# A change to a kernel

A Trainium2 kernel in Tile. Each change is traced through the code before it is run; then its result is given, and at the end why.

## The inputs

From the reference program:

~~~python
D_MODEL = 1024
BATCH = 1
SEQ = 256
DEPTH = 2
BRANCH_WIDTH = D_MODEL // 2
N_BRANCHES = 3
A_HEAD_DIM = 64
A_HEADS = BRANCH_WIDTH // A_HEAD_DIM
IDX_HEADS = 4
IDX_DIM = 64
INDEX_TOPK = 256
B_HEAD_DIM = 64
B_HEADS = BRANCH_WIDTH // B_HEAD_DIM
C_HEAD_DIM = 128
C_HEADS = BRANCH_WIDTH // C_HEAD_DIM
CONV_WIDTH = 4
DELTA_CHUNK = 64
Q_BLOCK = 128
ROPE_THETA = 500000.0
ROT_DIM = A_HEAD_DIM // 4
FFN_DIM = 2 * D_MODEL
NORM_EPS = 1e-6
L2_EPS = 1e-6
IN_SIZES = (
    A_HEADS * A_HEAD_DIM,
    A_HEAD_DIM,
    A_HEAD_DIM,
    IDX_HEADS * IDX_DIM,
    IDX_DIM,
    IDX_HEADS,
    3 * BRANCH_WIDTH,
    B_HEADS,
    3 * BRANCH_WIDTH,
    BRANCH_WIDTH,
    C_HEADS,
    C_HEADS,
    N_BRANCHES * D_MODEL,
)
IN_DIM = 7636
kernel_name = 'hybrid_dsa_fox_gdn_macaron'
_drawn_inputs = setup_inputs
def setup_inputs(seed: int = 0) -> dict:
    key = jax.random.key(seed)
    ks = jax.random.split(key, 24)
    f32 = jnp.float32
    def nrm(k, shape, scale):
        return jax.random.normal(k, shape, f32) * scale
    def gain(k, shape):
        return 1.0 + 0.02 * jax.random.normal(k, shape, f32)
    dt = jnp.exp(jax.random.uniform(ks[10], (DEPTH, C_HEADS), f32, np.log(0.001), np.log(0.1)))
    return {
        'x': nrm(ks[0], (BATCH, SEQ, D_MODEL), 1.0),
        'ffn1_norm': gain(ks[1], (DEPTH, D_MODEL)),
        'ffn1_w_in': nrm(ks[2], (DEPTH, D_MODEL, 2 * FFN_DIM), D_MODEL ** -0.5),
        'ffn1_w_out': nrm(ks[3], (DEPTH, FFN_DIM, D_MODEL), FFN_DIM ** -0.5),
        'mix_norm': gain(ks[4], (DEPTH, D_MODEL)),
        'w_in': nrm(ks[5], (DEPTH, D_MODEL, IN_DIM), D_MODEL ** -0.5),
        'b_gate': nrm(ks[6], (DEPTH, N_BRANCHES * D_MODEL), 0.1),
        'b_forget': 3.0 + nrm(ks[7], (DEPTH, B_HEADS), 0.5),
        'conv_w': nrm(ks[8], (DEPTH, CONV_WIDTH, 3 * BRANCH_WIDTH), CONV_WIDTH ** -0.5),
        'a_log': jnp.log(jax.random.uniform(ks[9], (DEPTH, C_HEADS), f32, 1.0, 16.0)),
        'dt_bias': dt + jnp.log(-jnp.expm1(-dt)),
        'delta_norm': gain(ks[11], (DEPTH, C_HEAD_DIM)),
        'w_branch_a': nrm(ks[12], (DEPTH, BRANCH_WIDTH, D_MODEL), BRANCH_WIDTH ** -0.5),
        'w_branch_b': nrm(ks[13], (DEPTH, BRANCH_WIDTH, D_MODEL), BRANCH_WIDTH ** -0.5),
        'w_branch_c': nrm(ks[14], (DEPTH, BRANCH_WIDTH, D_MODEL), BRANCH_WIDTH ** -0.5),
        'w_out': nrm(ks[15], (DEPTH, D_MODEL, D_MODEL), D_MODEL ** -0.5),
        'ffn2_norm': gain(ks[16], (DEPTH, D_MODEL)),
        'ffn2_w_in': nrm(ks[17], (DEPTH, D_MODEL, 2 * FFN_DIM), D_MODEL ** -0.5),
        'ffn2_w_out': nrm(ks[18], (DEPTH, FFN_DIM, D_MODEL), FFN_DIM ** -0.5),
        'final_norm': gain(ks[19], (D_MODEL,)),
    }
def setup_inputs(seed=0):
    import zlib
    import numpy as np
    out = dict(_drawn_inputs(seed))
    spreads = {}
    factors = {'ffn1_norm': 2.71, 'delta_norm': 5.07, 'ffn2_norm': 4.522, 'final_norm': 2.841}
    for name, (base, spread) in spreads.items():
        noise = np.random.default_rng([zlib.crc32(name.encode()), seed]).standard_normal(out[name].shape)
        drawn = base * np.exp(spread * noise) if base else spread * noise
        out[name] = jnp.asarray(drawn.astype(out[name].dtype))
    for name, factor in factors.items():
        out[name] = (out[name] * factor).astype(out[name].dtype)
    return out
~~~

## The kernel

This version passes the check below. Parts that the changes do not touch are left out, as marked.

~~~python
from contextlib import ExitStack
import numpy as np
import concourse.bass as bass
import concourse.tile as tile
from concourse import mybir
from concourse._compat import with_exitstack
F32 = mybir.dt.float32
F32R = mybir.dt.float32r
AF = mybir.ActivationFunctionType
OP = mybir.AluOpType
AX = mybir.AxisListType
P = 128
D = 1024
T = 256
KD = D // P
DEPTH = 2
FFN = 2 * D
BW = D // 2
CD = 128
EPS = 1e-6
L2_EPS = 1e-6
NEG = -1e30
GONE = -3e38
TOPK = T // 4
UK = 2
UN = 512
SCOLS = 468
S_IQ, S_IK, S_AK, S_AV, S_IW, S_BF, S_CB, S_CA = 0, 256, 320, 384, 448, 452, 460, 464
LEVELS = (16,)
C_ID, C_TRI, C_MASK, C_MASKT, C_LVL = 0, 128, 384, 640, 768
C_ROPE = C_LVL + 128 * len(LEVELS)
C_SEL = C_ROPE + 32
C_D16 = C_SEL + 10
C_O16 = C_D16 + 128
C_E16 = C_O16 + 128
N_CONST = C_E16 + 16
P_NORM, P_CONV = 0, 24
N_PAR = 72
R_DN, R_ALOG, R_DT, R_BF = 0, 128, 132, 136
N_ROW = 144
LOG1P = [1.0 / (2 * i + 1) for i in range(9)]
CP = 0.6
CADD = 1
SEQ = (("g", 0), ("g", 1), ("b", 0), ("g", 2), ("b", 1), ("b", 2))
PACE = 0.6
OFF = 1000
EOFF = 1000
GD = 3.0
LIM = 3.0
class Engine:
    def __init__(self, emit, engine, fixed, per):
        self.emit, self.engine, self.fixed, self.per, self.t = emit, engine, fixed, per, 0.0
    def __getattr__(self, name):
        f = getattr(self.engine, name)
        def call(*args, **kw):
            aps = [a for a in (*args, *kw.values()) if hasattr(a, "shape")]
            n = max(int(np.prod(a.shape[1:])) for a in aps)
# ... lines 58 to 68 left out
class Emit:
# ... lines 70 to 77 left out
        self.V = Engine(self, nc.vector, 0.07, 0.00104)
        self.S = Engine(self, nc.scalar, 0.1, 0.00083)
        self.G = Engine(self, nc.gpsimd, 0.1, 0.0022)
        self.tasks = []
        self.raw, self.parts = {}, {}
        self.dma_i = self.split_i = self.used = 0
    def issue_dma(self):
        i = self.dma_i
        if i < len(self.units):
            ap, n = self.units[i]
            r = self.raw_pool.tile([P, UK, UN], F32, name=f"raw{i}", tag="raw")
            self.nc.sync.dma_start(r[:, :, :n], ap)
            self.raw[i] = r
            self.dma_i += 1
    def split(self):
# ... lines 93 to 97 left out
        hi = self.hl_pool.tile([P, UK, UN], F32R, name=f"hi{i}", tag="hi")
        lo = self.hl_pool.tile([P, UK, UN], F32R, name=f"lo{i}", tag="lo")
        with self.tc.high_priority(offset=OFF):
            self.S.activation(hi[:, :, :n], r[:, :, :n], AF.Copy)
            self.V.tensor_tensor(lo[:, :, :n], r[:, :, :n], hi.bitcast(F32)[:, :, :n], op=OP.subtract)
        self.parts[i] = (hi, lo)
        self.split_i += 1
        self.issue_dma()
    def next_unit(self):
        while self.split_i < min(self.used + self.n_hl, len(self.units)):
            self.split()
        self.used += 1
        return self.parts.pop(self.used - 1)
    def mm(self, out, lhsT, rhs, start=True, stop=True, cost=0.218):
        self.nc.tensor.matmul(out, lhsT, rhs, start=start, stop=stop, skip_group_check=True)
        self.t += cost
    def tr(self, out, in_, ident):
        self.nc.tensor.transpose(out, in_, ident)
        self.t += 0.11
    def add(self, gen, rank=0, pace=PACE):
        task = [self.t, gen, self.t, rank, pace]
        self.tasks.append(task)
        self.tasks.sort(key=lambda a: a[3])
        return task
    def run(self, gen):
        task = self.add(gen)
        self.step(task)
        return task
    def step(self, task):
        self.fin, self.chain, self.last = self.t, self.t, None
        try:
            d = next(task[1]) or 0.0
            task[2] = max(task[2], self.fin + 0.25) + d
            task[0] = self.t + task[4] * max(task[2] - self.t, 0.0)
        except StopIteration:
            self.tasks = [a for a in self.tasks if a is not task]
    def live(self, task):
        return any(a is task for a in self.tasks)
    def tick(self):
        for task in list(self.tasks):
            if max(self.V.t, self.S.t) > self.t + self.limit:
                return
            if task[0] <= self.t and self.live(task):
                self.step(task)
    def finish(self, task):
        while self.live(task):
            self.step(task)
    def finish_all(self):
        while self.tasks:
            self.step(min(self.tasks, key=lambda a: a[0]))
@with_exitstack
def trunk_kernel(ctx: ExitStack, tc: tile.TileContext, x, consts, par, rows, bgate, fnorm,
# ... lines 150 to 153 left out
    cp = ctx.enter_context(tc.tile_pool(name="cp", bufs=1))
    rawp = ctx.enter_context(tc.tile_pool(name="rawp", bufs=4))
    hlp = ctx.enter_context(tc.tile_pool(name="hlp", bufs=3))
    wk = ctx.enter_context(tc.tile_pool(name="wk", bufs=2))
    dp = ctx.enter_context(tc.tile_pool(name="dp", bufs=2, space=bass.MemoryType.DRAM))
    ps = ctx.enter_context(tc.tile_pool(name="ps", bufs=4, space=bass.MemoryType.PSUM))
    pa = ctx.enter_context(tc.tile_pool(name="pa", bufs=2, space=bass.MemoryType.PSUM))
    pc = ctx.enter_context(tc.tile_pool(name="pc", bufs=2, space=bass.MemoryType.PSUM))
# ... lines 162 to 178 left out
    E = Emit(tc, rawp, hlp, units, 4, 3)
    V, S, G = E.V, E.S, E.G
    xs = cp.tile([P, 2, D], F32, name="xs")
    for tb in range(2):
        nc.sync.dma_start(xs[:, tb, :], x[tb])
    cst = cp.tile([P, N_CONST], F32, name="cst")
    nc.scalar.dma_start(cst, consts)
    prm = cp.tile([P, DEPTH, N_PAR], F32, name="prm")
    nc.scalar.dma_start(prm, par)
    for _ in range(4):
        E.issue_dma()
    row = cp.tile([P, DEPTH, N_ROW], F32, name="row")
    nc.scalar.dma_start(row, bass.AP(tensor=rows.tensor, offset=rows.offset,
                                     ap=[[0, P], [N_ROW, DEPTH], [1, N_ROW]]))
    ident = cst[:, C_ID:C_ID + P]
    tri1 = cst[:, C_TRI:C_TRI + 2 * P]
    ones = cst[:, C_TRI + P:C_TRI + 2 * P]
    mask = cst[:, C_MASK:C_MASK + 2 * P]
    maskT = cst[:, C_MASKT:C_MASKT + P]
    mhalf = cp.tile([P, 8], F32, name="mhalf")
    V.memset(mhalf, -0.5)
    phalf = cp.tile([P, 8], F32, name="phalf")
    V.memset(phalf, 0.5)
    has_m = any(p == "m" for p, _ in phases)
    if has_m:
        ohr = cp.tile([P, 8], F32R, name="ohr")
        V.tensor_copy(ohr, cst[:, C_SEL + 2:C_SEL + 10])
    def k4(name, dt=F32):
        return wk.tile([P, 1024], dt, name=name, tag="k4", bufs=21)
    def ktiles(name, n):
        return [v3(k4(name, F32R), 4) for _ in range(n)]
    def kt(s, k, n=1):
        return s[k // 4][:, k % 4, :] if n == 1 else s[k // 4][:, k % 4:k % 4 + n, :]
    def kt32(s, k, n=1):
        a = s[k // 4].bitcast(F32)
        return a[:, k % 4, :] if n == 1 else a[:, k % 4:k % 4 + n, :]
    def v3(t, a):
        return t.rearrange("p (a b) -> p a b", a=a)
    def sumsq(ssq, n):
        for tb in range(2):
            sq = wk.tile([P, 512], F32, name="sq", tag="k2", bufs=6)
            S.activation(sq, xs[:, tb, n * 512:(n + 1) * 512], AF.Square,
                                 accum_out=ssq[:, tb, n:n + 1])
    def rms(ssq):
        r = wk.tile([P, 2], F32, name="rstd", tag="rstd", bufs=2)
        V.tensor_tensor(r, ssq[:, :, 0], ssq[:, :, 1], op=OP.add)
        V.tensor_scalar(r, r, 1.0 / D, EPS, op0=OP.mult, op1=OP.add)
        G.tensor_tensor(out=r, in0=r, in1=mhalf[:, :2], op=OP.pow)
        return r
    def x_half(nrm, n, xh, xl, ssq):
        sumsq(ssq, n)
        yield
        for j in range(2):
            pt = (pa if j else pc).tile([P, 2, T], F32, name="xt", tag="s")
# ... lines 233 to 236 left out
            for i in range(2):
# ... lines 238 to 240 left out
                V.scalar_tensor_tensor(kt(xl, k), pt[:, i, :], gain, kt32(xh, k),
                                               op0=OP.mult, op1=OP.subtract)
    def new_xt():
        xh, xl = ktiles("xh", 2), ktiles("xl", 2)
        ssq = wk.tile([P, 2, 2], F32, name="ssq", tag="ssq", bufs=2)
        return xh, xl, ssq
    def form_a(pt, sh, sl, ks, wh, wl, n, first, last):
        for tb in range(2):
            t0 = tb * P
            for i in range(UK):
                k = ks + i
                a, b = first and i == 0, last and i == UK - 1
                E.mm(pt[tb][:, :n], kt(sh, k)[:, t0:t0 + P], wh[:, i, :n], a, False, 0.216)
                E.mm(pt[tb][:, :n], kt(sh, k)[:, t0:t0 + P], wl[:, i, :n], False, False, 0.216)
                E.mm(pt[tb][:, :n], kt(sl, k)[:, t0:t0 + P], wh[:, i, :n], False, b, 0.216)
                E.tick()
    def form_b(pt, sh, sl, ks, wh, wl, first, last):
        for m in range(4):
            o = pt[m // 2][:, (m % 2) * T:(m % 2 + 1) * T]
            m0 = m * P
            for i in range(UK):
                k = ks + i
                a, b = first and i == 0 and m % 2 == 0, last and i == UK - 1
                E.mm(o, wh[:, i, m0:m0 + P], kt(sh, k), a, False, 0.109)
                E.mm(o, wh[:, i, m0:m0 + P], kt(sl, k), False, False, 0.109)
                E.mm(o, wl[:, i, m0:m0 + P], kt(sh, k), False, b, 0.109)
            E.tick()
    def banks(name):
        return [ps.tile([P, 512], F32, name=name, tag="mm") for _ in range(2)]
    def gemm(sh, sl, form, n=UN, need=()):
        pt = banks("pt")
        for u in range(KD // UK):
            wh, wl = E.next_unit()
            for uu, task in need:
                if uu == u:
                    E.finish(task)
            if form == "a":
                form_a(pt, sh, sl, u * UK, wh, wl, n, u == 0, u == KD // UK - 1)
            else:
                form_b(pt, sh, sl, u * UK, wh, wl, u == 0, u == KD // UK - 1)
        return pt
    def ffn_act(pt, c, rs, hh, hl):
        h = []
        for tb in range(2):
            th = wk.tile([P, T], F32, name="th", tag="k1", bufs=5)
            S.activation(th, pt[tb][:, :T], AF.Tanh, scale=rs[:, 2 + tb:3 + tb])
            a = wk.tile([P, T], F32, name="ha", tag="k1", bufs=5)
            V.scalar_tensor_tensor(a, th, 1.0, pt[tb][:, :T], op0=OP.add, op1=OP.mult)
            b = wk.tile([P, T], F32, name="hb", tag="k1", bufs=5)
# ... lines 290 to 292 left out
        tp = (pa if c % 2 else pc).tile([P, 2, T], F32, name="hT", tag="s")
# ... lines 294 to 296 left out
        S.activation(kt(hh, 2 * c, 2), tp, AF.Copy)
        V.tensor_tensor(kt(hl, 2 * c, 2), tp, kt32(hh, 2 * c, 2), op=OP.subtract)
    def norm_gain(i, l):
        return prm[:, l, P_NORM + 8 * i:P_NORM + 8 * (i + 1)]
    def next_norm(pi):
        if pi + 1 < len(phases):
            p, l = phases[pi + 1]
            return norm_gain({"f1": 0, "m": 1, "f2": 2}[p], l)
        return None
    def ffn(pi, st):
# ... lines 307 to 311 left out
        for c in range(8):
            need = [(0, tasks[0]), (2, tasks[1])] if c == 0 else ()
            pt = gemm(xh, xl, "a", need=need)
            if c == 0:
                r = rms(ssq)
                rs = wk.tile([P, 6], F32, name="rs", tag="rs")
# ... lines 318 to 325 left out
                wh, wl = E.next_unit()
                E.finish(htask[u])
                form_a(pt, hh, hl, u * UK, wh, wl, UN, u == 0, u == 7)
            for tb in range(2):
                xn = xs[:, tb, n * 512:(n + 1) * 512]
                V.scalar_tensor_tensor(xn, pt[tb], 0.5, xn, op0=OP.mult, op1=OP.add)
            if nxt is not None:
                ntasks.append(E.run(x_half(nxt, n, new[0], new[1], new[2])))
            else:
                sumsq(new[2], n)
        return (*new, ntasks)
    def k2(name):
        return wk.tile([P, 512], F32, name=name, tag="k2", bufs=6)
    def tiny(name, n, bufs=2):
        return wk.tile([P, n], F32, name=name, tag="t_" + name, bufs=bufs)
    def rows_bc(r, name):
        pt = pa.tile([P, 512], F32, name="bc", tag="s")
        for tb in range(2):
            E.tr(pt[:, tb * P:(tb + 1) * P], r[:, tb:tb + 1].to_broadcast([P, P]), ident)
        o = wk.tile([P, T], F32, name=name, tag=name, bufs=1)
        S.activation(o, pt[:, :T], AF.Copy)
        return o
    def conv_evac(pt, xpad, rbc):
        for j in range(2):
            V.tensor_tensor(xpad[:, 2 * j:2 * j + 2, 3:], v3(pt[j], 2),
                                    rbc[:, None, :].to_broadcast([P, 2, T]), op=OP.mult)
    def conv(xpad, cw, blk, fm):
        f = v3(fm, 4)
        for m in range(4):
            w = lambda i: cw[:, 4 * (blk + m) + i:4 * (blk + m) + i + 1]
            S.activation(f[:, m, :], xpad[:, m, 0:T], AF.Copy, scale=w(0))
            for i in range(1, 4):
# ... lines 358 to 360 left out
        for j in range(2):
            s = slice(j * 512, (j + 1) * 512)
            th = k2("cth")
            S.activation(th, fm[:, s], AF.Tanh)
            V.scalar_tensor_tensor(fm[:, s], th, 1.0, fm[:, s], op0=OP.add, op1=OP.mult)
            yield
    def gates_small(l, sm, gd):
        rw = row[:, l]
        bc = lambda a, b: rw[:, None, a:b].to_broadcast([P, 2, b - a])
        z = tiny("z", 24)
        zv = v3(z, 2)
        V.tensor_tensor(zv[:, :, :8], sm[:, :, S_BF:S_BF + 8], bc(R_BF, R_BF + 8), op=OP.add)
        V.tensor_tensor(zv[:, :, 8:], sm[:, :, S_CA:S_CA + 4], bc(R_DT, R_DT + 4), op=OP.add)
        V.tensor_scalar(zv[:, :, :8], zv[:, :, :8], -1.0, None, op0=OP.mult)
        e = tiny("e", 24)
        V.scalar_tensor_tensor(e, z, -1.0, z, op0=OP.mult, op1=OP.max)
        S.activation(e, e, AF.Exp, scale=-1.0)
        bt = gd["beta"] = tiny("beta", 8)
        S.activation(v3(bt, 2), sm[:, :, S_CB:S_CB + 4], AF.Tanh, scale=0.5)
        ea = tiny("ea", 4)
        S.activation(ea, rw[:, R_ALOG:R_ALOG + 4], AF.Exp)
        V.tensor_scalar(bt, bt, 1.0, 0.5, op0=OP.add, op1=OP.mult)
        s = tiny("s", 24)
        V.tensor_scalar(s, e, 2.0, None, op0=OP.add)
        V.reciprocal(s, s)
        V.tensor_tensor(s, s, e, op=OP.mult)
        s2 = tiny("s2", 24)
        V.tensor_tensor(s2, s, s, op=OP.mult)
        p = tiny("p", 24)
        V.tensor_scalar(p, s2, LOG1P[-1], None, op0=OP.mult)
        for c in LOG1P[-2:0:-1]:
            V.scalar_tensor_tensor(p, p, c, s2, op0=OP.add, op1=OP.mult)
        V.scalar_tensor_tensor(p, p, 1.0, s, op0=OP.add, op1=OP.mult)
        V.tensor_scalar(z, z, 0.0, None, op0=OP.max)
        V.scalar_tensor_tensor(p, p, 2.0, z, op0=OP.mult, op1=OP.add)
        pv = v3(p, 2)
        lf = gd["lf"] = tiny("lf", 256, 1)
        V.tensor_scalar(lf.rearrange("p (t a h) -> p t a h", t=2, a=16),
                                pv[:, :, None, :8].to_broadcast([P, 2, 16, 8]), -1.0, None, op0=OP.mult)
        g = tiny("g", 8)
        V.scalar_tensor_tensor(v3(g, 2), pv[:, :, 8:], -1.0, ea[:, None, :].to_broadcast([P, 2, 4]),
                                       op0=OP.mult, op1=OP.mult)
        yield GD
        pt = pc.tile([P, 512], F32, name="gc", tag="s")
        E.mm(pt[:, 0:8], tri1[:, :P], g, True, True)
        E.mm(pt[:, 8:12], ones, g[:, 0:4], False, True)
        gc, ngc = gd["gc"], gd["ngc"] = tiny("gc", 12), tiny("ngc", 8)
        V.tensor_copy(gc, pt[:, 0:12])
        V.tensor_scalar(ngc, gc[:, :8], -1.0, None, op0=OP.mult)
        eg = gd["eg"] = tiny("eg", 12)
        S.activation(eg, gc, AF.Exp)
        kd = gd["kdec"] = tiny("kdec", 4)
        V.tensor_tensor(kd, gc[:, 8:12], gc[:, 0:4], op=OP.subtract)
        S.activation(kd, kd, AF.Exp)
    def branch_c(l, qkv, gd, hh, hl, need):
# ... lines 416 to 418 left out
        q4, kk4, vv4 = v3(fq, 4), v3(fk, 4), v3(fv, 4)
        ssk = tiny("ssk", 8)
        eT = []
        for t in range(2):
            pt = pc.tile([P, 512], F32, name="gr", tag="s")
            for h in range(4):
                E.tr(pt[:, h * P:(h + 1) * P], gd["gc"][:, 4 * t + h:4 * t + h + 1].to_broadcast([P, P]), ident)
            e = k2("eT")
            V.tensor_tensor(v3(e, 4), v3(pt, 4), maskT[:, None, :].to_broadcast([P, 4, P]), op=OP.add)
            for h in range(4):
                c = 4 * t + h
# ... lines 430 to 432 left out
            yield
        nT, wT = k4("nT"), k4("wT")
        sc = tiny("sc", 8)
        junk = tiny("junk", P)
        for t in range(2):
            for hp in range(2):
                pt = pc.tile([P, 2, 2, P], F32, name="gq", tag="s")
# ... lines 440 to 447 left out
                                                   accum_out=ssk[:, c:c + 1])
                c = 4 * t + 2 * hp
                s = sc[:, c:c + 2]
                V.tensor_scalar(ssk[:, c:c + 2], ssk[:, c:c + 2], L2_EPS, None, op0=OP.add)
                V.reciprocal(s, ssk[:, c:c + 2])
                V.tensor_tensor(s, s, gd["beta"][:, c:c + 2], op=OP.mult)
                for i in range(2):
                    ee = eT[t][:, (2 * hp + i) * P:(2 * hp + i + 1) * P]
                    for j, dst in ((0, nT), (1, wT)):
                        V.scalar_tensor_tensor(dst[:, (c + i) * P:(c + i + 1) * P], pt[:, i, j, :],
                                                       sc[:, c + i:c + i + 1], ee, op0=OP.mult, op1=OP.mult)
                yield
        rk = tiny("rk", 8)
        G.tensor_tensor(out=rk, in0=ssk, in1=phalf, op=OP.pow)
        kdf = tiny("kdf", 4)
        V.tensor_tensor(kdf, gd["kdec"], sc[:, :4], op=OP.mult)
        aq = tiny("aq", 8)
        for t in range(2):
            pt = pc.tile([P, 512], F32, name="qt", tag="s")
            for h in range(4):
                E.tr(pt[:, h * P:(h + 1) * P], q4[:, h, t * P:(t + 1) * P], ident)
            for h in range(4):
                c = 4 * t + h
                S.activation(junk, pt[:, h * P:(h + 1) * P], AF.Square, accum_out=aq[:, c:c + 1])
            yield
        V.tensor_scalar(aq, aq, L2_EPS, CD * EPS, op0=OP.add, op1=OP.mult)
        rv, kd = k4("rv"), k2("kd")
        for t in range(2):
            pt = pc.tile([P, 512], F32, name="vt", tag="s")
            for h in range(4):
                E.tr(pt[:, h * P:(h + 1) * P], vv4[:, h, t * P:(t + 1) * P], ident)
            for h in range(4):
                c = 4 * t + h
                S.activation(rv[:, c * P:(c + 1) * P], pt[:, h * P:(h + 1) * P], AF.Copy,
                                     scale=rk[:, c:c + 1])
            yield
        pt = pc.tile([P, 512], F32, name="kt", tag="s")
        for h in range(4):
            E.tr(pt[:, h * P:(h + 1) * P], kk4[:, h, 0:P], ident)
        for h in range(4):
            S.activation(kd[:, h * P:(h + 1) * P], pt[:, h * P:(h + 1) * P], AF.Copy, scale=kdf[:, h:h + 1])
        yield
        Z, X, T1 = k4("Z"), k4("X"), k4("T1")
        half = lambda a, t: a[:, t * 512:(t + 1) * 512]
        nd, nb, zc = k4("nd"), [k4("nb") for _ in range(2)], tiny("zc", P, 1)
        for t in range(2):
            V.tensor_tensor(v3(half(nd, t), 4), v3(half(nT, t), 4),
                            cst[:, None, C_O16:C_O16 + P].to_broadcast([P, 4, P]), op=OP.mult)
        cp16 = tiny("cp16", P, 1)
        V.tensor_reduce(v3(cp16, 8), nd.rearrange("p (q k r) -> p q r k", q=8, k=8), axis=AX.X, op=OP.add)
        G.tensor_copy(v3(zc, 8), cst[:, None, C_E16:C_E16 + 16].to_broadcast([P, 8, 16]))
        dr = dp.tile([P, P], F32, name="dr", tag="dr")
        nc.sync.dma_start(dr, cp16)
        for i in range(2):
            nc.sync.dma_start(nb[i], bass.AP(tensor=dr.tensor, offset=dr.offset + i * 1024,
                                               ap=[[2048, 8], [0, 16], [1, 1024]]))
        yield 4.0
        zv = v3(zc, 8)
        tmp = tiny("ztmp", P, 1)
        for m in range(15):
            k = 15 - m
            G.tensor_tensor(out=v3(tmp, 8)[:, :, :k], in0=nb[m // 8].rearrange("p (m q r) -> p m q r", m=8, q=8)[:, m % 8, :, m + 1:],
                            in1=zv[:, :, m:m + 1].to_broadcast([P, 8, k]), op=OP.mult)
            G.tensor_tensor(out=zv[:, :, m + 1:], in0=zv[:, :, m + 1:], in1=v3(tmp, 8)[:, :, :k], op=OP.subtract)
            if m % 4 == 3:
                yield
        for t in range(2):
            V.tensor_tensor(half(Z, t).rearrange("p (q k r) -> p q k r", q=4, k=8),
                            zv[:, 4 * t:4 * t + 4, None, :].to_broadcast([P, 4, 8, 16]),
                            cst[:, None, C_D16:C_D16 + P].rearrange("p o (k r) -> p o k r", k=8).to_broadcast([P, 4, 8, 16]),
                            op=OP.mult)
            V.transpose(half(X, t), half(Z, t))
        for t in range(2):
            pt = pc.tile([P, 512], F32, name="t1", tag="s")
            for h in range(4):
                c = 4 * t + h
                E.mm(pt[:, h * P:(h + 1) * P], nT[:, c * P:(c + 1) * P], X[:, c * P:(c + 1) * P])
            V.tensor_tensor(v3(half(T1, t), 4), v3(pt, 4),
                            cst[:, None, C_LVL:C_LVL + P].to_broadcast([P, 4, P]), op=OP.mult)
            yield
        for t in range(2):
            pt = pc.tile([P, 512], F32, name="dz", tag="s")
            for h in range(4):
                c = 4 * t + h
                E.mm(pt[:, h * P:(h + 1) * P], T1[:, c * P:(c + 1) * P], Z[:, c * P:(c + 1) * P])
            V.tensor_tensor(half(Z, t), half(Z, t), pt, op=OP.subtract)
            V.transpose(half(X, t), half(Z, t))
            yield
        nv, xv, zv8, tv = v3(nT, 8), v3(X, 8), v3(Z, 8), v3(T1, 8)
        for b in (32, 64):
            tops = range(0, P, 2 * b)
            for src in range(2):
                for r0 in tops:
                    top, bot = slice(r0, r0 + b), slice(r0 + b, r0 + 2 * b)
                    pt = pc.tile([P, 512], F32, name="lv", tag="s")
# ... lines 543 to 553 left out
            if b == 32:
                pt = pc.tile([P, 512], F32, name="xz", tag="s")
# ... lines 556 to 559 left out
                yield
        vh, o = T1, X
        St = k2("St")
        def solve(t):
            pt = pc.tile([P, 512], F32, name="vh", tag="s")
            for h in range(4):
                c = 4 * t + h
                E.mm(pt[:, h * P:(h + 1) * P], Z[:, c * P:(c + 1) * P], rv[:, c * P:(c + 1) * P])
            S.activation(half(vh, t), pt, AF.Copy)
        def wv(t):
            pt = pc.tile([P, 512], F32, name="wv", tag="s")
            for h in range(4):
                c = 4 * t + h
                E.mm(pt[:, h * P:(h + 1) * P], wT[:, c * P:(c + 1) * P], vh[:, c * P:(c + 1) * P])
            return pt
        solve(0)
        yield
        pt = pc.tile([P, 512], F32, name="st", tag="s")
# ... lines 578 to 580 left out
        pt = wv(0)
        V.tensor_copy(half(o, 0), pt)
        yield
        pt = pc.tile([P, 512], F32, name="ks", tag="s")
        for h in range(4):
            E.mm(pt[:, h * P:(h + 1) * P], kk4[:, h, P:T], St[:, h * P:(h + 1) * P])
        eks = k2("eks")
        for h in range(4):
            S.activation(eks[:, h * P:(h + 1) * P], pt[:, h * P:(h + 1) * P], AF.Copy,
                                 scale=gd["eg"][:, 4 + h:5 + h])
        V.tensor_tensor(half(rv, 1), half(rv, 1), eks, op=OP.subtract)
        pt = pc.tile([P, 512], F32, name="qs", tag="s")
        for h in range(4):
# ... lines 594 to 600 left out
        pt = wv(1)
        V.tensor_tensor(half(o, 1), half(o, 1), pt, op=OP.add)
        so = tiny("so", 8)
        for c in range(8):
            S.activation(junk, o[:, c * P:(c + 1) * P], AF.Square, accum_out=so[:, c:c + 1])
        V.scalar_tensor_tensor(so, so, 1.0 / CD, aq, op0=OP.mult, op1=OP.add)
        G.tensor_tensor(out=so, in0=so, in1=mhalf, op=OP.pow)
# ... lines 608 to 612 left out
        for j in range(2):
            pt = pc.tile([P, 2, T], F32, name="yc", tag="s")
# ... lines 615 to 620 left out
            S.activation(kt(hh, 8 + 2 * j, 2), pt, AF.Copy)
            V.tensor_tensor(kt(hl, 8 + 2 * j, 2), pt, kt32(hh, 8 + 2 * j, 2), op=OP.subtract)
    def rope(t, n0, nh):
        for tb in range(2):
            v = t[:, tb, n0:n0 + 64 * nh].rearrange("p (h d) -> p h d", d=64)
            x1, x2 = v[:, :, 0:8], v[:, :, 8:16]
            c = cst[:, None, C_ROPE + 8 * tb:C_ROPE + 8 * tb + 8].to_broadcast([P, nh, 8])
            s = cst[:, None, C_ROPE + 16 + 8 * tb:C_ROPE + 24 + 8 * tb].to_broadcast([P, nh, 8])
            r = [tiny(f"rp{i}", 64).rearrange("p (h d) -> p h d", d=8)[:, :nh, :] for i in range(4)]
            for o, a, b in ((r[0], x1, c), (r[1], x2, s), (r[2], x2, c), (r[3], x1, s)):
                G.tensor_tensor(out=o, in0=a, in1=b, op=OP.mult)
            G.tensor_tensor(out=x1, in0=r[0], in1=r[1], op=OP.subtract)
            G.tensor_tensor(out=x2, in0=r[2], in1=r[3], op=OP.add)
    def softmax_pv(br, bias, score, pv, hh, hl):
# ... lines 635 to 637 left out
        def logits(j):
            b, p0, npair = jobs[j]
            n = P * (b + 1)
            L = k4("L")
            lv = L.rearrange("p (h s) -> p h s", s=n)
            nh = 2 * npair
            mx, rs = tiny("mx", 8, 3), tiny("rsum", 8, 3)
            pts = [pa.tile([P, npair, n], F32, name="lg", tag="s") for _ in range(2)]
            for i in range(npair):
                for g in range(2):
                    score(pts[g][:, i, :], rows[g], p0 + i, g, b, i == 0)
            for g in range(2):
                V.tensor_tensor(lv[:, g * npair:(g + 1) * npair, :], pts[g],
                                bias(b)[:, None, :].to_broadcast([P, npair, n]), op=OP.add)
            V.tensor_reduce(mx[:, :nh], lv, axis=AX.X, op=OP.max, negate=True)
            for h in range(nh):
# ... lines 654 to 659 left out
        def transposes(j):
            b, p0, npair = jobs[j]
            lv = pr.pop(j)
            ptt[j] = []
            for kb in range(b + 1):
                for h0 in range(0, 2 * npair, 4):
                    pt = pa.tile([P, 512], F32, name="pT", tag="s")
                    for h in range(4):
                        E.tr(pt[:, h * P:(h + 1) * P], lv[:, h0 + h, kb * P:(kb + 1) * P], ident)
                    o = k2("PT")
                    S.activation(o, pt, AF.Copy)
                    ptt[j].append(o)
        def values(j):
            b, p0, npair = jobs[j]
            pts = ptt.pop(j)
            pt = pa.tile([P, npair, P], F32, name="pv", tag="s")
# ... lines 676 to 697 left out
    def branch_a(sm, aq, hh, hl):
# ... lines 699 to 709 left out
        for tb in range(2):
            pt = pa.tile([P, 4, P], F32, name="ti", tag="s")
# ... lines 712 to 719 left out
        for b in range(2):
            n = P * (b + 1)
            r = k4("rel")
            for g in range(2):
                pt = pa.tile([P, 2, T], F32, name="ix", tag="s")
# ... lines 725 to 728 left out
            sc = wk.tile([P, T], F32, name="score", tag="k1", bufs=5)
# ... lines 730 to 743 left out
            bb = wk.tile([P, T], F32, name="selb", tag=f"selb{b}", bufs=1)
# ... lines 745 to 747 left out
            if b == 0:
                for tb in range(2):
                    pt = pa.tile([P, 4, P], F32, name="tq", tag="s")
# ... lines 751 to 753 left out
        def score(o, rr, p, g, b, first):
            E.mm(o, qv[rr, p, b * P:(b + 1) * P], iv[rr, 3, :P * (b + 1)], first, True, cost=0.217 * (b + 1))
        def pv(pt, rows, pe, po, p0, npair, kb, first, last):
            for rr, m in zip(rows, (pe, po)):
                E.mm(pt[rr].rearrange("p a b -> p (a b)"), sm[:, kb, S_AV:S_AV + 64], m, first, last,
                     cost=0.12 * npair)
        yield from softmax_pv(0, lambda b: bias[b][:, :P * (b + 1)], score, pv, hh, hl)
    def branch_b(gd, bq, bk, bv, hh, hl, after):
        E.finish(after)
        pt = pa.tile([P, 512], F32, name="cc", tag="s")
# ... lines 764 to 766 left out
        cr = wk.tile([P, T], F32R, name="cr", tag="cr", bufs=1)
        cq = wk.tile([P, T], F32R, name="cq", tag="cq", bufs=1)
        ct = wk.tile([P, T], F32, name="ct", tag="ct", bufs=1)
        V.tensor_copy(cq, pt[:, 0:T])
        V.tensor_scalar(ct, cq.bitcast(F32), cst[:, C_SEL:C_SEL + 1], None, op0=OP.mult)
        V.scalar_tensor_tensor(cr, pt[:, 0:T], cst[:, C_SEL + 1:C_SEL + 2], ct,
                                       op0=OP.mult, op1=OP.subtract)
        yield
        qv, kv, vv = v3(bq, 4), v3(bk, 4), v3(bv, 2)
        def score(o, rr, p, g, b, first):
            n = P * (b + 1)
            h = 2 * p + g
            E.mm(o, qv[rr, p, b * P:(b + 1) * P], kv[rr, p, :n], first, False, cost=0.217 * (b + 1))
            E.mm(o, ohr[rr, h:h + 1].to_broadcast([64, P]), cr[rr, :n], False, True, cost=0.109)
        def pv(pt, rows, pe, po, p0, npair, kb, first, last):
            for i in range(npair):
                for g, m in enumerate((pe, po)):
                    h = 2 * (p0 + i) + g
                    E.mm(pt[rows[g], i, :], vv[:, kb, 64 * h:64 * h + 64], m[:, i * P:(i + 1) * P],
                         first and i == 0, last, cost=0.135)
        yield from softmax_pv(1, lambda b: mask[:, P * (1 - b):], score, pv, hh, hl)
    def mixer(pi, st):
        xh, xl, ssq, tasks = st
# ... lines 790 to 792 left out
        cw = wk.tile([P, 48], F32, name="cw", tag="cw", bufs=1)
        S.mul(cw, prm[:, l, P_CONV:P_CONV + 48], 0.5)
        xpads = wk.tile([P, 2, 4, T + 3], F32, name="xpads", tag="mrg", bufs=1)
# ... lines 796 to 798 left out
        for c in range(3):
            pt = gemm(xh, xl, "b", need=[(0, tasks[0]), (2, tasks[1])] if c == 0 else ())
            if c == 0:
                r = rms(ssq)
                r8 = tiny("r8", 2)
                V.tensor_scalar(r8, r, 0.125, None, op0=OP.mult)
                rbc = rows_bc(r, "rbc")
                rbc8 = wk.tile([P, T], F32, name="rbc8", tag="rbc8", bufs=1)
                G.tensor_scalar(rbc8, rbc, 0.125, None, op0=OP.mult)
            xpad = xpads[:, c % 2]
            with tc.high_priority(offset=EOFF):
                conv_evac(pt, xpad, rbc)
                fm = k4("fm" + "qkv"[c])
            need.append(E.run(conv(xpad, cw, 4 * c, fm)))
            qkv.append(fm)
        pt = gemm(xh, xl, "a", n=SCOLS)
        sm = wk.tile([P, 2, SCOLS], F32, name="sm", tag="sm", bufs=1)
        with tc.high_priority(offset=EOFF):
            for tb in range(2):
                S.activation(sm[:, tb, :], pt[tb][:, :SCOLS], AF.Copy, scale=r[:, tb:tb + 1])
        need.append(E.run(gates_small(l, sm, gd)))
        if CADD == 0:
            tcc = E.add(branch_c(l, qkv, gd, hh, hl, need), -1, CP)
        pt = gemm(xh, xl, "a")
        aq = k4("aq")
        with tc.high_priority(offset=EOFF):
            for tb in range(2):
                S.activation(v3(aq, 2)[:, tb, :], pt[tb], AF.Copy, scale=r8[:, tb:tb + 1])
        if CADD == 1:
            tcc = E.add(branch_c(l, qkv, gd, hh, hl, need), -1, CP)
        ta = E.run(branch_a(sm, v3(aq, 2), hh, hl))
        if CADD == 2:
            tcc = E.add(branch_c(l, qkv, gd, hh, hl, need), -1, CP)
        pt = gemm(xh, xl, "a")
        zs = gd["zs"] = k4("zs")
        with tc.high_priority(offset=EOFF):
            for tb in range(2):
                z = zs[:, tb * 512:(tb + 1) * 512]
                S.activation(z, pt[tb], AF.Copy, scale=r[:, tb:tb + 1])
                th = k2("zth")
                S.activation(th, z, AF.Tanh, scale=0.5)
                V.scalar_tensor_tensor(z, th, 1.0, z, op0=OP.add, op1=OP.mult)
                dn = row[:, l, None, R_DN:R_DN + P].to_broadcast([P, 4, P])
                V.scalar_tensor_tensor(v3(z, 4), v3(z, 4), 0.5, dn, op0=OP.mult, op1=OP.mult)
        if CADD == 3:
            tcc = E.add(branch_c(l, qkv, gd, hh, hl, need), -1, CP)
        bqk = []
        for i in range(2):
            pt = gemm(xh, xl, "b")
            o = k4("bqk")
            with tc.high_priority(offset=EOFF):
                for j in range(2):
                    V.tensor_tensor(v3(o[:, j * 512:(j + 1) * 512], 2), v3(pt[j], 2),
                                            (rbc8, rbc)[i][:, None, :].to_broadcast([P, 2, T]), op=OP.mult)
            bqk.append(o)
        pt = gemm(xh, xl, "a")
        bv = k4("bv")
        with tc.high_priority(offset=EOFF):
            for tb in range(2):
                S.activation(v3(bv, 2)[:, tb, :], pt[tb], AF.Copy, scale=r[:, tb:tb + 1])
        tbb = E.add(branch_b(gd, bqk[0], bqk[1], bv, hh, hl, ta))
        m = wk.tile([P, 2, D], F32, name="mrg", tag="mrg", bufs=1)
        mt = []
        mh, ml = [None] * 2, [None] * 2
        def m_half(n):
            yield
            mh[n], ml[n] = ktiles("mh", 1)[0], ktiles("ml", 1)[0]
            for j in range(2):
                pt = (pa if j else pc).tile([P, 2, T], F32, name="mt", tag="s")
                for i in range(2):
                    k = 4 * n + 2 * j + i
                    for tb in range(2):
                        E.tr(pt[:, i, tb * P:(tb + 1) * P], m[:, tb, k * P:(k + 1) * P], ident)
                k = 4 * n + 2 * j
                S.activation(kt(mh, k, 2), pt, AF.Copy, scale=0.5)
                V.scalar_tensor_tensor(kt(ml, k, 2), pt, 0.5, kt32(mh, k, 2), op0=OP.mult, op1=OP.subtract)
        gates = [[], [], []]
        def gate(br):
            for n in range(2):
                bg = k2("bg")
                nc.sync.dma_start(bg, bass.AP(tensor=bgate.tensor,
                                                offset=bgate.offset + l * 3 * D + br * D + n * 512,
                                                ap=[[0, P], [1, 512]]))
                pt = gemm(xh, xl, "a")
                tt = wk.tile([P, 2, 512], F32, name="gate", tag="gate", bufs=4)
                with tc.high_priority(offset=EOFF):
                    for tb in range(2):
                        V.scalar_tensor_tensor(tt[:, tb, :], pt[tb], r[:, tb:tb + 1], bg, op0=OP.mult, op1=OP.add)
                        S.activation(tt[:, tb, :], tt[:, tb, :], AF.Tanh, scale=0.5)
                gates[br].append(tt)
        def branch(br):
            ts = gates[br]
            E.finish((ta, tbb, tcc)[br])
            for n in range(2):
                pt = banks("pbr")
                for u in range(2):
                    wh, wl = E.next_unit()
                    form_a(pt, hh, hl, 4 * br + UK * u, wh, wl, UN, u == 0, u == 1)
                with tc.high_priority(offset=EOFF):
                    for tb in range(2):
                        mm = m[:, tb, n * 512:(n + 1) * 512]
                        if br == 0:
                            V.scalar_tensor_tensor(mm, ts[n][:, tb, :], 1.0, pt[tb], op0=OP.add, op1=OP.mult)
                        else:
                            tmp = k2("mtmp")
                            V.scalar_tensor_tensor(tmp, ts[n][:, tb, :], 1.0, pt[tb], op0=OP.add, op1=OP.mult)
                            V.tensor_tensor(mm, mm, tmp, op=OP.add)
                if br == 2:
                    mt.append(E.run(m_half(n)))
        for kind, br in SEQ:
            (gate if kind == "g" else branch)(br)
        new = new_xt()
        po = [banks("pmo") for _ in range(2)]
# ... lines 912 to 921 left out
                    if n == 0:
                        ntasks = [E.run(x_half(nxt, 0, *new)) if nxt is not None else sumsq(new[2], 0)]
        ntasks.append(E.run(x_half(nxt, 1, *new)) if nxt is not None else sumsq(new[2], 1))
        return (*new, ntasks)
    first = new_xt()
    g0 = norm_gain({"f1": 0, "m": 1, "f2": 2}[phases[0][0]], phases[0][1])
    st = (*first, [E.run(x_half(g0, n, *first)) for n in range(2)])
    for pi, (p, l) in enumerate(phases):
        st = ffn(pi, st) if p != "m" else mixer(pi, st)
    E.finish_all()
    r = rms(st[2])
    for n in range(2):
        gf = wk.tile([P, 512], F32, name="gf", tag="k2", bufs=6)
        nc.sync.dma_start(gf, bass.AP(tensor=fnorm.tensor, offset=fnorm.offset + n * 512, ap=[[0, P], [1, 512]]))
        for tb in range(2):
            o = wk.tile([P, 512], F32, name="of", tag="k2", bufs=6)
            V.scalar_tensor_tensor(o, xs[:, tb, n * 512:(n + 1) * 512], r[:, tb:tb + 1], gf,
                                           op0=OP.mult, op1=OP.mult)
            (nc.sync if tb else nc.scalar).dma_start(out[tb, :, n * 512:(n + 1) * 512], o)
def pack(w, n=UN):
    lead = w.shape[:-2]
    k, c = w.shape[-2:]
    w = w.reshape(*lead, k // (UK * P), UK, P, c // n, n)
    a = len(lead)
    return np.ascontiguousarray(w.transpose(*range(a), a + 3, a, a + 2, a + 1, a + 4))
def pack_ffn_in(w):
    l, k, c = w.shape
    w = w.reshape(l, k, 2, 8, c // 16).transpose(0, 1, 3, 2, 4).reshape(l, k, c)
    return pack(w)
def shape_consts():
# ... lines 952 to 962 left out
    c[:, C_D16:C_D16 + P] = i[:, None] // 16 == i[None, :] // 16
    c[:, C_O16:C_O16 + P] = c[:, C_D16:C_D16 + P] - np.eye(P)
    c[:, C_E16:C_E16 + 16] = i[:, None] % 16 == i[None, :16]
    pos = np.arange(T, dtype=np.float32)
    inv = np.power(np.float32(500000.0), -np.arange(0, 16, 2, dtype=np.float32) / np.float32(16))
# ... lines 968 to 978 left out
def layout(inp):
# ... lines 980 to 983 left out
    par[:, :, P_CONV:] = a["conv_w"].reshape(DEPTH, 4, 12, P).transpose(3, 0, 2, 1).reshape(P, DEPTH, 48)
    rows = np.concatenate([a["delta_norm"], a["a_log"], a["dt_bias"], a["b_forget"]], axis=1)
    w = a["w_in"]
    o = np.cumsum([0, 512, 64, 64, 256, 64, 4, 1536, 8, 1536, 512, 4, 4, 3072])
    col = lambda i: w[:, :, o[i]:o[i + 1]]
    wms = pack(np.concatenate([col(3), col(4), col(1), col(2), col(5), col(7), col(10), col(11)], axis=2), SCOLS)[:, 0]
    wmx = pack(np.concatenate([col(8), col(0), col(6), col(9), col(12)], axis=2))
    wbr = np.stack([pack(a["w_branch_" + n]) for n in "abc"], axis=1)
    return {
        "x": a["x"].reshape(2, P, D), "consts": shape_consts(), "par": par, "rows": rows,
# ... lines 994 to 998 left out
def kernel(**inputs):
# ... lines 1000 to 1003 left out
    for name, v in layout(inputs).items():
        v = np.ascontiguousarray(v)
        arrays[f"in_{name}"] = v
        args[name] = nc.dram_tensor(f"in_{name}", v.shape, mybir.dt.from_np(v.dtype), kind="ExternalInput").ap()
    out = nc.dram_tensor("out_0", (2, P, D), F32, kind="ExternalOutput").ap()
# ... lines 1009 to 1013 left out
~~~

## The check

Each version is built for the chip and then run in the instruction-level simulator with its race detector on. The run must end, and the outputs must be finite and agree with the reference within bounds. A version can fail by a data race, a semaphore race, a deadlock, NaN or inf, wrong values, a read of memory that it has not written, or a refusal by the build. The simulator fills memory that was never written with NaN and refuses most reads of bytes that still belong to an earlier tile. Tile gives a tile its slot at its first write; tiles of one tag take their slots in the order in which the code first writes them, while other ready work may be reordered; a deadlock over slots is found when the kernel is built.

## Change 1, to the kernel above

~~~diff
--- before.py
+++ after.py
@@ -39,8 +39,11 @@
 R_DN, R_ALOG, R_DT, R_BF = 0, 128, 132, 136
 N_ROW = 144
 LOG1P = [1.0 / (2 * i + 1) for i in range(9)]
-CP = 0.6
-CADD = 1
+CP = 0.4
+K2 = 6
+K4 = 21
+GB = 2
+CADD = 3
 SEQ = (("g", 0), ("g", 1), ("b", 0), ("g", 2), ("b", 1), ("b", 2))
 PACE = 0.6
 OFF = 1000
@@ -204,7 +207,7 @@
         ohr = cp.tile([P, 8], F32R, name="ohr")
         V.tensor_copy(ohr, cst[:, C_SEL + 2:C_SEL + 10])
     def k4(name, dt=F32):
-        return wk.tile([P, 1024], dt, name=name, tag="k4", bufs=21)
+        return wk.tile([P, 1024], dt, name=name, tag="k4", bufs=K4)
     def ktiles(name, n):
         return [v3(k4(name, F32R), 4) for _ in range(n)]
     def kt(s, k, n=1):
@@ -216,7 +219,7 @@
         return t.rearrange("p (a b) -> p a b", a=a)
     def sumsq(ssq, n):
         for tb in range(2):
-            sq = wk.tile([P, 512], F32, name="sq", tag="k2", bufs=6)
+            sq = wk.tile([P, 512], F32, name="sq", tag="k2", bufs=K2)
             S.activation(sq, xs[:, tb, n * 512:(n + 1) * 512], AF.Square,
                                  accum_out=ssq[:, tb, n:n + 1])
     def rms(ssq):
@@ -335,7 +338,7 @@
                 sumsq(new[2], n)
         return (*new, ntasks)
     def k2(name):
-        return wk.tile([P, 512], F32, name=name, tag="k2", bufs=6)
+        return wk.tile([P, 512], F32, name=name, tag="k2", bufs=K2)
     def tiny(name, n, bufs=2):
         return wk.tile([P, n], F32, name=name, tag="t_" + name, bufs=bufs)
     def rows_bc(r, name):
@@ -457,6 +460,20 @@
                         V.scalar_tensor_tensor(dst[:, (c + i) * P:(c + i + 1) * P], pt[:, i, j, :],
                                                        sc[:, c + i:c + i + 1], ee, op0=OP.mult, op1=OP.mult)
                 yield
+        half = lambda a, t: a[:, t * 512:(t + 1) * 512]
+        nd, nb, zc = k4("nd"), [k4("nb") for _ in range(2)], tiny("zc", P, 1)
+        for t in range(2):
+            V.tensor_tensor(v3(half(nd, t), 4), v3(half(nT, t), 4),
+                            cst[:, None, C_O16:C_O16 + P].to_broadcast([P, 4, P]), op=OP.mult)
+        cp16 = tiny("cp16", P, 1)
+        V.tensor_reduce(v3(cp16, 8), nd.rearrange("p (q k r) -> p q r k", q=8, k=8), axis=AX.X, op=OP.add)
+        G.tensor_copy(v3(zc, 8), cst[:, None, C_E16:C_E16 + 16].to_broadcast([P, 8, 16]))
+        dr = dp.tile([P, P], F32, name="dr", tag="dr")
+        nc.sync.dma_start(dr, cp16)
+        for i in range(2):
+            nc.sync.dma_start(nb[i], bass.AP(tensor=dr.tensor, offset=dr.offset + i * 1024,
+                                               ap=[[2048, 8], [0, 16], [1, 1024]]))
+        yield
         rk = tiny("rk", 8)
         G.tensor_tensor(out=rk, in0=ssk, in1=phalf, op=OP.pow)
         kdf = tiny("kdf", 4)
@@ -487,21 +504,6 @@
         for h in range(4):
             S.activation(kd[:, h * P:(h + 1) * P], pt[:, h * P:(h + 1) * P], AF.Copy, scale=kdf[:, h:h + 1])
         yield
-        Z, X, T1 = k4("Z"), k4("X"), k4("T1")
-        half = lambda a, t: a[:, t * 512:(t + 1) * 512]
-        nd, nb, zc = k4("nd"), [k4("nb") for _ in range(2)], tiny("zc", P, 1)
-        for t in range(2):
-            V.tensor_tensor(v3(half(nd, t), 4), v3(half(nT, t), 4),
-                            cst[:, None, C_O16:C_O16 + P].to_broadcast([P, 4, P]), op=OP.mult)
-        cp16 = tiny("cp16", P, 1)
-        V.tensor_reduce(v3(cp16, 8), nd.rearrange("p (q k r) -> p q r k", q=8, k=8), axis=AX.X, op=OP.add)
-        G.tensor_copy(v3(zc, 8), cst[:, None, C_E16:C_E16 + 16].to_broadcast([P, 8, 16]))
-        dr = dp.tile([P, P], F32, name="dr", tag="dr")
-        nc.sync.dma_start(dr, cp16)
-        for i in range(2):
-            nc.sync.dma_start(nb[i], bass.AP(tensor=dr.tensor, offset=dr.offset + i * 1024,
-                                               ap=[[2048, 8], [0, 16], [1, 1024]]))
-        yield 4.0
         zv = v3(zc, 8)
         tmp = tiny("ztmp", P, 1)
         for m in range(15):
@@ -511,6 +513,7 @@
             G.tensor_tensor(out=zv[:, :, m + 1:], in0=zv[:, :, m + 1:], in1=v3(tmp, 8)[:, :, :k], op=OP.subtract)
             if m % 4 == 3:
                 yield
+        Z, X, T1 = k4("Z"), k4("X"), k4("T1")
         for t in range(2):
             V.tensor_tensor(half(Z, t).rearrange("p (q k r) -> p q k r", q=4, k=8),
                             zv[:, 4 * t:4 * t + 4, None, :].to_broadcast([P, 4, 8, 16]),
@@ -875,12 +878,12 @@
         gates = [[], [], []]
         def gate(br):
             for n in range(2):
-                bg = k2("bg")
+                bg = wk.tile([P, 512], F32, name="bg", tag="bg", bufs=2)
                 nc.sync.dma_start(bg, bass.AP(tensor=bgate.tensor,
                                                 offset=bgate.offset + l * 3 * D + br * D + n * 512,
                                                 ap=[[0, P], [1, 512]]))
                 pt = gemm(xh, xl, "a")
-                tt = wk.tile([P, 2, 512], F32, name="gate", tag="gate", bufs=4)
+                tt = wk.tile([P, 2, 512], F32, name="gate", tag="gate", bufs=GB)
                 with tc.high_priority(offset=EOFF):
                     for tb in range(2):
                         V.scalar_tensor_tensor(tt[:, tb, :], pt[tb], r[:, tb:tb + 1], bg, op0=OP.mult, op1=OP.add)
@@ -931,10 +934,10 @@
     E.finish_all()
     r = rms(st[2])
     for n in range(2):
-        gf = wk.tile([P, 512], F32, name="gf", tag="k2", bufs=6)
+        gf = wk.tile([P, 512], F32, name="gf", tag="k2", bufs=K2)
         nc.sync.dma_start(gf, bass.AP(tensor=fnorm.tensor, offset=fnorm.offset + n * 512, ap=[[0, P], [1, 512]]))
         for tb in range(2):
-            o = wk.tile([P, 512], F32, name="of", tag="k2", bufs=6)
+            o = wk.tile([P, 512], F32, name="of", tag="k2", bufs=K2)
             V.scalar_tensor_tensor(o, xs[:, tb, n * 512:(n + 1) * 512], r[:, tb:tb + 1], gf,
                                            op0=OP.mult, op1=OP.mult)
             (nc.sync if tb else nc.scalar).dma_start(out[tb, :, n * 512:(n + 1) * 512], o)
~~~

### Trace

1. The diff, hunk by hunk.
 - Constants: `CP` 0.6 to 0.4, `CADD` 1 to 3, new `K2 = 6`, `K4 = 21`, `GB = 2`. `SEQ` stands in the context, unaltered.
 - `k4`, `sumsq`, `k2`, `gf` and `of` take `bufs` from `K4` and `K2`; tags "k4" and "k2".
 - `branch_c`: the block with `half`, `nd`, `nb`, `zc`, `cp16`, `dr` and the three DMAs moves up, before `rk`; its `yield 4.0` becomes `yield`.
 - `Z, X, T1 = k4(...)` moves down, after the loop over `m`.
 - `gate`: `bg` leaves tag "k2" for its own tag "bg" with 2 slots; tag "gate" goes from 4 slots to `GB`, which is 2.

2. `K2` and `K4` equal the literals that they replace, 6 and 21. All of them are module-level names, set before `trunk_kernel` runs. These hunks alter nothing by themselves.

3. SBUF space. A "gate" slot is 2 × 512 × 4 = 4096 bytes per partition, so two fewer slots give back 8192. Tag "bg" adds 2 × 2048 = 4096. The net is 4096 bytes less, so no space refusal can come from this diff.

4. `CADD = 3`. `tcc` is now bound after the `zs` gemm by `if CADD == 3:`. Its first use is `E.finish((ta, tbb, tcc)[br])` in `branch`, much later, so the name exists. `gd["zs"]` is set before the task is added and `gates_small` was started earlier. `E.add` with rank -1 only queues the generator, and `E.finish` drives it to its end in any case. `CP` only sets the pace. The trace of the Python code does not fail here.

5. The moved block: who writes its sources? `half(nT, t)` is read by `nd`. `nT` is filled for both `t` and both `hp` by the `V.scalar_tensor_tensor(dst[...])` loop, with c + i running over 0..7, and that loop is complete before the new place. `cst` is loaded at the start. `cp16` is the reduce output, `dr` is written by `nc.sync.dma_start(dr, cp16)`, and `nb[i]` is read out of `dr`. The second DMA reads DRAM bytes that the first writes. The Trainium skill's DMA page says that the same queue does not order such a pair, so a completion wait is needed. The access still names `dr.tensor`, a tile of pool `dp`, exactly as the lines did at the old place; the move alters no operand of this pair. The closing of that dependency lies in Tile's tracking and is unaffected by position.

6. Do later users still find their names? `half` is used by `Z`, `X`, `T1`, `rv` and `vh`, all after the new definition. `zv = v3(zc, 8)` follows. The recurrence reads `nb[m // 8]` and `zc`. `Z`, `X` and `T1` are first touched in the two loops right behind their new `k4` calls: `Z` by `V.tensor_tensor`, `X` by `V.transpose`, `T1` after the "t1" matmuls. No read of `Z`, `X` or `T1` stands between the old place and the new one. `yield` without a value gives None, and `next(task[1]) or 0.0` accepts it.

7. First-write order in tag "k4" changes: `nd` and `nb` now come before `rv`, and `Z`, `X`, `T1` come after. `nd` and the two `nb` tiles are held longer while `Z`, `X` and `T1` are taken later. The peak of live "k4" tiles depends on `branch_a`, `softmax_pv` and other partly omitted lines, so it cannot be formed. This point stays open, and any fault it produced would be a wait over slots.

8. Tag "bg" with two slots. One `bg` per `n` is read only by the `V.scalar_tensor_tensor(tt[:, tb, :], pt[tb], r..., bg, ...)` of the same `n`. Its release depends on that evacuation only. The operand is [P, 512] fp32 in SBUF with `pt[tb]` as the sole PSUM input, which is legal.

9. Tag "gate" with two slots, run through `SEQ` = g0, g1, b0, g2, b1, b2.
 - `gate(0)`: n = 0 writes tile A0, n = 1 writes tile A1. Both slots are now taken.
 - `gate(1)`: n = 0 needs tile B0 and n = 1 needs tile B1.
 - `branch(0)`: reads `ts[n][:, tb, :]`, that is A0 and then A1, in `V.scalar_tensor_tensor(mm, ts[n][:, tb, :], 1.0, pt[tb], ...)`.

 These reads are the last accessors of A0 and A1. So B0 cannot be given a slot until `branch(0)` with n = 0 has evacuated. Can `branch(0)` run ahead of B0's first write? Since other ready work may be reordered, the question is which resources `branch(0)` needs.

10. PSUM tag "mm" in pool `ps`, four slots. `banks` takes two tiles each time, [P, 512] fp32 = 2048 bytes = one bank each.
 - `gate(0)` n = 0 takes two and n = 1 takes two. Their evacuations write A0 and A1, which have slots, so all four banks come free.
 - `gate(1)` n = 0 then takes two banks, M0 and M1. The only readers of these tiles are the writes into B0 (`tt[:, tb, :]` for tb = 0, 1).
 - `gate(1)` n = 1 takes the other two banks, M2 and M3, read only by the writes into B1.
 - `branch(0)` n = 0 calls `banks("pbr")` and needs a fifth and sixth tile of tag "mm".

11. Could "pbr" be first written before the tiles of `gate(1)`? Tiles of one tag are first written in code order, and both `gate(1)` gemms stand before `branch(0)`. By then M0..M3 hold all four slots. The first "pbr" matmul waits for M0's release.

12. The cycle, closed:
 - M0 is released only after B0's first write reads it.
 - B0 needs a "gate" slot, hence the release of A0 (or A1, which is read later still).
 - A0 is released only after the `branch(0)` n = 0 evacuation, which reads `pt[tb]` of "pbr".
 - "pbr" needs M0's slot.

 `high_priority(offset=EOFF)` changes the choice among ready instructions and makes none of these ready. Other tags do not help: `pa` and `pc` are separate pools, and no path uses "mm" without being queued in that order.

13. Is the passing code consistent with this reading? With four "gate" slots, A0, A1, B0 and B1 all fit, so M0..M3 drain and "pbr" gets banks. Then `gate(2)` reuses A0 and A1 after `branch(0)`. The count of 4 matches `SEQ`, which opens two gates before the first branch. With `GB = 2`, an order g, b, g, b would have been needed; `SEQ` was not altered.

14. Ranking. The slot cycle between "gate" (2) and "mm" (4) holds in every mixer phase and on every schedule, and a cycle over slots is found while the kernel is built. The moved block and the new "bg" tag show no fault. The open point on "k4" would at most be another wait over slots. The forecast is a deadlock, reported at the build, at the first mixer's `gate(1)` and `branch(0)`.

Verdict before the run: it deadlocks (chance of passing: 3 in 100).

### Result

The version deadlocked.

~~~text
DeadlockException: Deadlock detected!
Tile bg_3580 (needed by I-3581, InstDMACopy from kernel.py::882) is waiting for a slot of tag 'bg' (without tag= or offset=, a tile's tag is its name) of pool 'wk' (bufs=2); all of that tag's slots are held by bg_3338, bg_3419.
Tile gate_3414 (needed by I-3415, InstTensorScalarPtr from kernel.py::70) is waiting for a slot of tag 'gate' (without tag= or offset=, a tile's tag is its name) of pool 'wk' (bufs=2); all of that tag's slots are held by gate_3163, gate_3333.
Tile pbr_3500 (needed by I-3508, InstMatmult from kernel.py::115) is waiting for a slot of tag 'mm' of pool 'ps' (bufs=4); all of that tag's slots are held by pt_3340, pt_3341, pt_3421, pt_3422.
Tile hi103_3520 (needed by I-3522, InstActivation from kernel.py::70) is waiting for a slot of tag 'hi' of pool 'hlp' (bufs=3); all of that tag's slots are held by hi100_3459, hi101_3477, hi102_3502.
Tile raw107_3524 (needed by I-3525, InstDMACopy from kernel.py::92) is waiting for a slot of tag 'raw' of pool 'rawp' (bufs=4); all of that tag's slots are held by raw103_3445, raw104_3463, raw105_3481, raw106_3506.
If the tiles on a line above must be live at the same time, raise bufs= for their tag or give some of them another tag.
  line 1012, in kernel: with tile.TileContext(nc, schedule_with_timeline_sim=True) as tc:
~~~

## Trying a fix

Step 12 found this cycle: `gate_3414` is B0, `gate_3163` and `gate_3333` are A0 and A1, `pt_3340`, `pt_3341`, `pt_3421`, `pt_3422` are M0 to M3, and `pbr_3500` waits. `GB = 2` causes it; a third slot lets B0 drain M0 and M1.

~~~diff
--- before.py
+++ after.py
@@ -43,5 +43,5 @@
 K2 = 6
 K4 = 21
-GB = 2
+GB = 3
 CADD = 3
 SEQ = (("g", 0), ("g", 1), ("b", 0), ("g", 2), ("b", 1), ("b", 2))
~~~

B0 takes the third slot and empties M0 and M1. "pbr" takes them, its evacuation releases A0, and B1 then drains M2 and M3; `gate(2)` and `branch(1)` repeat the pattern. One slot adds 4096 bytes, so "gate" plus "bg" again equals the passing kernel's space. Two "bg" slots suffice, since each turns over with its gate. The remaining risk is a hidden wait in "k4", where the moved tiles change the order, but the message lists no "k4" line. Chance of passing: 78 in 100.

The patched version passed the check.

The run confirms that the third "gate" slot cures the fault for the check; the patched version was not run on a chip. It adds no ordering to the failing version. It gives up one of the two "gate" slots that the change saved, and the last evacuation of `gate(1)` still waits for `branch(0)`. `GB = 4` would remove that wait for 4096 more bytes per partition. No run tested the moved block or "bg" alone.

## Why change 1 failed

Tiles of one tag are first written in code order, and a slot is freed only after its tile's last accessor, here a reader. A writer that waits for a slot must therefore not hold what the reader that frees the slot needs. `SEQ` opens two gates, each of two tiles, before the first `branch`. Before the change `bufs=4` gave all four of these tiles a slot, so every "mm" bank could drain.

On a chip. The build stops while the instructions are being ordered, so no program exists and nothing reaches a chip.

The trace in hindsight. The forecast of a deadlock was right, and steps 9 to 12 decided it. Step 7 is false in "`nd` and the two `nb` tiles are held longer": the last reader of `nd` is `V.tensor_reduce(v3(cp16, 8), nd.rearrange(...` directly behind its writes, in both orders; only the `nb` tiles span more code. It is also false in "`Z`, `X` and `T1` are taken later": a slot is taken at the first write, and the first writes of these three stand behind the loop over `m` in both orders, so moving their `k4` calls changes nothing. Step 7 left the "k4" peak open because of left-out lines; the patched version keeps that order with `K4 = 21` and passed, which settles the doubt for the build. The two-slot "bg" tag and the moved block also stand in the patched version.

To carry over. When a change lowers `bufs` of a tag, count the tiles of that tag that the issue sequence opens before the first reader that frees one, then check whether that reader needs slots held by the waiting writers.
